# A change to a kernel

A Trainium2 kernel in raw Bass. Each change is traced through the code before it is run; then its result is given, and at the end why.

## The inputs

From the reference program:

~~~python
D_MODEL = 1024
BATCH = 1
SEQ = 512
DEPTH = 1
DEC_BATCH = 8
DEC_SEQ = 4
PAST_LEN = 1024
PAGE_SIZE = 128
HEAD_DIM = 64
CONV_CH = D_MODEL // 4
WINDOWS = (128, 512, 2048)
DILATIONS = (1, 4, 16)
N_DIL_GROUPS = len(WINDOWS)
HEADS_PER_GROUP = (D_MODEL - CONV_CH) // (N_DIL_GROUPS * HEAD_DIM)
N_ATTN_HEADS = N_DIL_GROUPS * HEADS_PER_GROUP
ATTN_WIDTH = N_ATTN_HEADS * HEAD_DIM
N_STEPS = WINDOWS[0] // DILATIONS[0]
N_KEYS = N_STEPS + 1
BLK = 128
CONV_K = 3
N_BUCKETS = 32
MAX_DISTANCE = WINDOWS[-1]
N_EXPERTS = 64
TOP_K = 8
N_ROUTE_GROUPS = 8
TOPK_GROUPS = 4
D_EXPERT = D_MODEL // 4
ROUTED_SCALE = 2.5
MOE_CHUNK = 512
RMS_EPS = 1e-6
N_PROJ = 3 * ATTN_WIDTH + 3 * CONV_CH
kernel_name = 'hymba_dilated_swa_shortconv_moe_step'
~~~

The reference program's inputs, by name, type and shape:

~~~text
x_prompt: float32 [1, 512, 1024]
x_sample: float32 [8, 4, 1024]
c_prompt: float32 [1, 1024]
c_sample: float32 [8, 1024]
cache_k_w128: float32 [1, 8, 128, 4, 64]
cache_v_w128: float32 [1, 8, 128, 4, 64]
cache_k_w512: float32 [1, 8, 512, 4, 64]
cache_v_w512: float32 [1, 8, 512, 4, 64]
cache_k_w2048: float32 [1, 8, 1024, 4, 64]
cache_v_w2048: float32 [1, 8, 1024, 4, 64]
state_conv: float32 [1, 8, 2, 256]
rel_bias: float32 [32, 12]
norm1_g: float32 [1, 1024]
norm2_g: float32 [1, 1024]
w_ada: float32 [1, 1024, 6144]
b_ada: float32 [1, 6144]
w_in: float32 [1, 1024, 3072]
q_norm_g: float32 [1, 64]
k_norm_g: float32 [1, 64]
conv_w: float32 [1, 3, 256]
w_o: float32 [1, 1024, 1024]
w_router: float32 [1, 1024, 64]
b_router: float32 [1, 64]
w_gate_e: float32 [1, 64, 1024, 256]
w_up_e: float32 [1, 64, 1024, 256]
w_down_e: float32 [1, 64, 256, 1024]
w_gate_s: float32 [1, 1024, 256]
w_up_s: float32 [1, 1024, 256]
w_down_s: float32 [1, 256, 1024]
~~~

## The kernel

This version passes the check below. Parts that the changes do not touch are left out, as marked.

~~~python
from contextlib import ExitStack
import numpy as np
import concourse.bass as bass
from concourse import mybir
F32 = mybir.dt.float32
BF16 = mybir.dt.bfloat16
I32 = mybir.dt.int32
ALU = mybir.AluOpType
ACT = mybir.ActivationFunctionType
AX = mybir.AxisListType.X
P = 128
D = 1024
# ... lines 13 to 16 left out
B = 8
T = 4
NS = B * T
NTOK = SEQ + NS
TILES = 5
SAMPLE = 4
ORDER = [4, 0, 1, 2, 3]
G = 3
# ... lines 25 to 29 left out
NE = 64
# ... lines 31 to 36 left out
EPS = 1e-6
SEC = 6 * D
ADA_W = 256
# ... lines 40 to 43 left out
RING = 3
KB = 3
VB = 7
# ... lines 47 to 54 left out
TR = NTOK + P
ET = 2
# ... lines 57 to 162 left out
def build(nc, a, out):
# ... lines 164 to 171 left out
    y_d = nc.dram_tensor("y_d", [TR, D], F32, kind="Internal").ap()
# ... lines 173 to 179 left out
    with ExitStack() as ctx:
# ... lines 181 to 208 left out
        x_t = tensor(TILES, D)
# ... lines 210 to 226 left out
        m2 = [[at(m_smp + D * (3 * s + i), D) for i in range(3)] for s in range(2)]
        h_row = [at(m_att + D * i, D) for i in range(2)]
        junk = at(m_att + 2 * D, D)
        crow = at(m_att, D, parts=1 + B)
        csig = at(m_att + D, D, parts=1 + B)
        sc_t = [at(m_att + 768 * i, 768) for i in range(2)]
# ... lines 233 to 239 left out
        def const(name, parts=P, w=None):
            o, width = CST[name]
            return cst[0:parts, o:o + (w or width)]
# ... lines 243 to 260 left out
        ss1, rs1, ss2, rs2 = (small[:, 8 * i:8 * i + TILES] for i in range(4))
# ... lines 262 to 264 left out
        h2_row = h_row
        sg = at(m_cv, 2, NTOK)
        y_row = [at(m_cv + 2 * NTOK + D * i, D) for i in range(2)]
        RW = TILES * NE
        r_sc, r_sel, r_ma, r_mr, r_m, r_g, r_pos, r_t8, r_gt, r_eq = (at(m_vr + RW * i, RW) for i in range(10))
# ... lines 270 to 286 left out
        meta = tensor(P + 8, parts=1).bitcast(I32)
        ecol = tensor(1)
# ... lines 289 to 295 left out
        pb = [ctx.enter_context(nc.psum_tensor(f"pb{i}", [P, 512], F32)) for i in range(8)]
        s_cst, s_oh, s_in, s_x = sem("s_cst"), sem("s_oh"), sem("s_in"), sem("s_x")
        s_ring = [sem(f"s_ring{i}") for i in range(RING)]
# ... lines 299 to 304 left out
        s_ss1, s_var1, s_sd1, s_rs1 = sem("s_ss1"), sem("s_var1"), sem("s_sd1"), sem("s_rs1")
# ... lines 306 to 313 left out
        s_vb = [sem(f"s_vb{i}") for i in range(VB)]
# ... lines 315 to 318 left out
        s_S, s_add, s_mx, s_ex, s_P, s_Tp, s_T, s_O, s_Oe = (sem(n) for n in (
# ... lines 320 to 322 left out
        s_ss2, s_var2, s_sd2, s_h2, s_h2p, s_h2T = (sem(n) for n in (
            "s_ss2", "s_var2", "s_sd2", "s_h2", "s_h2p", "s_h2T"))
        s_h2w = [sem(f"s_h2w{i}") for i in range(2)]
        s_yw = [sem(f"s_yw{i}") for i in range(2)]
        s_lg, s_rz, s_sc, s_su, s_sg, s_hs, s_sd_, s_ysh, s_M, s_G, s_gw, s_rank, s_ecol, s_eT, s_meta = (
            sem(n) for n in ("s_lg", "s_rz", "s_sc", "s_su", "s_sg", "s_hs", "s_sd_", "s_ysh", "s_M", "s_G", "s_gw",
                             "s_rank", "s_ecol", "s_eT", "s_meta"))
        s_zero, s_zw, s_g2 = sem("s_zero"), sem("s_zw"), sem("s_g2")
        s_oneh, s_im, s_ix, s_tp, s_xa, s_xd, s_gc, s_upg, s_up, s_si, s_he, s_dn, s_ya, s_yd, s_ixs, s_sca = (
            sem(n) for n in ("s_oneh", "s_im", "s_ix", "s_tp", "s_xa", "s_xd", "s_gc", "s_upg", "s_up", "s_si", "s_he",
                             "s_dn", "s_ya", "s_yd", "s_ixs", "s_sca"))
        s_ga = [sem(f"s_ga{i}") for i in range(ET)]
        s_wgu = [sem(f"s_wgu{i}") for i in range(ET)]
        s_wdn = [sem(f"s_wdn{i}") for i in range(ET)]
# ... lines 337 to 356 left out
        def tok(j):
            return slice(P * j, P * j + (NS if j == SAMPLE else P))
        def nt(j):
            return NS if j == SAMPLE else P
# ... lines 361 to 365 left out
        def _(eng):
            eng.dma_start(cst[:], a["k_cst"]).then_inc(s_cst, 16)
            eng.dma_start(crow[0:1, :], a["c_prompt"]).then_inc(s_in, 16)
            eng.dma_start(crow[1:1 + B, :], a["c_sample"]).then_inc(s_in, 16)
            eng.dma_start(rows19[0:16, :], a["state_conv"].rearrange("z b j c -> (z b j) c")).then_inc(s_in, 16)
            eng.dma_start(rows19[16:19, :], a["conv_w"].rearrange("z j c -> (z j) c")).then_inc(s_in, 16)
            for n, (kind, i) in enumerate(items):
# ... lines 373 to 381 left out
                if kind == "ada":
# ... lines 383 to 388 left out
                    for q, col in enumerate(cols):
                        eng.dma_start(ada_row(n, q), col.to_broadcast([1 + B, ADA_W])).then_inc(s_ring[n % RING], 16)
# ... lines 391 to 398 left out
                    src = a["w_down_s"].rearrange("z (k p) n -> p (z k) n", p=P)
                else:
                    dst = slot[:, 0:KD * FE].rearrange("p (k n) -> p k n", k=KD)
                    src = a["w_gate_s" if kind == "sgate" else "w_up_s"].rearrange("z (k p) n -> p (z k) n", p=P)
                eng.dma_start(dst, src).then_inc(s_ring[n % RING], 16)
                if n == 2:
                    for r in range(DIL):
                        eng.dma_start(x_t[:, r, :], xp[r]).then_inc(s_x, 16)
                    eng.dma_start(x_t[0:NS, SAMPLE, :], xs).then_inc(s_x, 16)
            eng.wait_ge(s_pjv, 10)
            for r in range(DIL):
                for g in range(G):
# ... lines 411 to 413 left out
            eng.dma_start(new_d[2], v_r[0:NS, SAMPLE, :]).then_inc(s_vout, 16)
            for i in range(3):
                eng.wait_ge(s_kout[i], KOUT[i])
            eng.wait_ge(s_vout, 16 * (DIL * G + 1))
            for kv, dsts in ((1, k_sample), (2, v_sample)):
                for g in range(G):
# ... lines 420 to 422 left out
            for j, tt in enumerate(ORDER):
                eng.wait_ge(s_h2, j + 1)
                eng.dma_start(h2_d[tok(tt), 0:D], h2_row[j % 2][0:nt(tt), :]).then_inc(s_h2w[j % 2], 16)
            eng.wait_ge(s_G, 1)
            for tt in range(TILES):
                eng.dma_start(h2_d[tok(tt), D:HROW], r_g[0:nt(tt), NE * tt:NE * (tt + 1)]).then_inc(s_gw, 16)
            eng.wait_ge(s_meta, 1)
            groups = eng.value_load(meta[0:1, P:P + 1], min_val=1, max_val=P // ET - 1)
            def weights(s, e, i):
                eng.wait_ge(s_up, ET * i + s + 1)
                for q, name in ((0, "w_gate_e"), (1, "w_up_e")):
                    eng.dma_start(wgu[s][:, q], a[name][0, bass.ds(e, 1)].rearrange("e (k p) f -> p (e k) f", p=P)
                                  ).then_inc(s_wgu[s], 16)
                eng.wait_ge(s_dn, 2 * (ET * i + s + 1))
                eng.dma_start(wdn[s], a["w_down_e"][0, bass.ds(e, 1)].rearrange("e (k p) n -> p (e k) n", p=P)
# ... lines 438 to 456 stand in the diff
            eng.wait_ge(s_caches, 16 * len(copies))
            eng.wait_ge(s_newrows, 16 * 6)
            eng.wait_ge(s_yout, 16 * TILES)
        @block.gpsimd
        def _(eng):
# ... lines 462 to 464 left out
            eng.dma_start(sel[:], a["k_sel"].rearrange("q (g t p) -> q g t p", g=G, t=T)).then_inc(s_oh, 16)
# ... lines 466 to 469 left out
            eng.dma_start(br[:], a["b_router"].to_broadcast([P, NE])).then_inc(s_small, 16)
# ... lines 471 to 510 left out
            def values(n):
                g, b = sc_row(n)
                if n >= VB:
                    eng.wait_ge(s_spv, n - VB + 1)
                w = KEYS[g]
                rows = v_cache[g][0, b].rearrange("(l r) h d -> l (r h d)", r=DILS[g])
                eng.dma_start(v_buf[n % VB][0:w, 0:(GW if g == 0 else D)], rows[0:w, 0:(GW if g == 0 else D)]
                              ).then_inc(s_vb[n % VB], 16)
            eng.wait_ge(s_sco, G * B)
            for n in range(VB):
# ... lines 521 to 529 stand in the diff
                eng.wait_ge(s_modw[i], 16 * ((ADA_N - ADA_1) // 4))
            for s in (1, 0):
                for i, sec in ((0, 2), (1, 4), (2, 3)):
                    for dst, src in bcast(m2[s][i], sec, s == 1):
# ... lines 534 to 539 left out
            eng.dma_start(y_d[NTOK:TR, :], zero[:, 0:D]).then_inc(s_sca, 16)
            eng.wait_ge(s_x1, 15)
            eng.wait_ge(s_ss2, TILES)
# ... lines 543 to 546 left out
            for i in range(2):
                eng.wait_ge(s_h2w[i], 16 * (3 - i))
            eng.wait_ge(s_gw, 16 * TILES)
            eng.wait_ge(s_meta, 1)
            groups = eng.value_load(meta[0:1, P:P + 1], min_val=1, max_val=P // ET - 1)
# ... lines 552 to 554 left out
            def gather(s, t):
                eng.wait_ge(s_ix, gathers)
                eng.reg_add(gathers, gathers, 1)
                eng.wait_ge(s_meta, 1)
# ... lines 559 to 563 left out
            for i in range(2):
                eng.wait_ge(s_yw[i], 16 * (3 - i))
            with eng.Fori(0, groups) as i:
                for s in range(ET):
# ... lines 568 to 576 left out
                    eng.wait_ge(s_meta, 1)
                    eng.indirect_dma_start(out=y_d, out_offset=bass.IndirectOffsetOnAxis(ap=ixs[s][:, 0:1], axis=0),
                                           in_=yo[s][:], in_offset=None, compute_op=ALU.add).then_inc(s_sca, 16)
            eng.wait_ge(s_sca, 16 * ET * groups + 16)
            for s in range(ET):
                eng.wait_ge(s_ga[s], 16 * (groups + 1))
            eng.nop().then_inc(s_all, 1)
        @block.scalar
        def _(eng):
            eng.wait_ge(s_in, 16 * 4)
            eng.activation(csig[:], crow[:], ACT.Sigmoid).then_inc(s_csig, 1)
            eng.wait_ge(s_cT, 2)
            eng.activation(cT[:], pb[6][:, 0:72], ACT.Copy).then_inc(s_smallT, 1)
            eng.activation(t19[:].rearrange("p a b -> p (a b)"), pb[6][:, 192:230], ACT.Copy).then_inc(s_smallT, 1)
            eng.wait_ge(s_x, 16 * TILES)
            eng.wait_ge(s_var1, 1)
            for j in range(TILES):
                if j:
                    eng.wait_ge(s_ss1, j)
                eng.activation(junk[0:nt(j), :], x_t[0:nt(j), j, :], ACT.Square,
                               accum_out=ss1[0:nt(j), j:j + 1]).then_inc(s_ss1, 1)
            eng.wait_ge(s_var1, 2)
            eng.activation(rs1, ss1, ACT.Sqrt).then_inc(s_sd1, 1)
            for i in range(ADA_1):
                half, c0 = 1 - ADA_W * i // D, ADA_W * i % D
                eng.wait_ge(s_each, i + 1)
                eng.activation(m1[0][half][:, c0:c0 + ADA_W], pb[6 + i % 2][:, 0:ADA_W], ACT.Copy)
                eng.activation(m1[1][half][0:NS, c0:c0 + ADA_W], pb[6 + i % 2][0:NS, ADA_W:2 * ADA_W],
                               ACT.Copy).then_inc(s_m1, 1)
            for q in range(9):
                eng.wait_ge(s_bmm, q + 1)
                if q < 5:
                    w = 512 if q < 4 else 256
                    eng.activation(bv[:, 512 * q:512 * q + w], pb[q % 4][0:G * H, 0:w], ACT.Copy).then_inc(s_bev, 1)
                else:
                    eng.activation(bs[:, SW * (q - 5):SW * (q - 4)], pb[q % 4][0:G * H, 0:SW],
                                   ACT.Copy).then_inc(s_bev, 1)
            for j, tt in enumerate(ORDER):
                for half in range(2):
                    eng.wait_ge(s_hTp, 2 * j + half + 1)
                    n = nt(tt)
                    eng.activation(hT[:, 4 * half:4 * half + 4, tok(tt)],
                                   pb[2 + half][:, 0:4 * n].rearrange("p (k n) -> p k n", k=4),
                                   ACT.Copy).then_inc(s_hT, 1)
            def qk_out(z):
                c, tt = z // 5, ORDER[z % 5]
                n = nt(tt)
                eng.wait_ge(s_qkp, z + 1)
                dst = (qT, kT)[c // 2][:, 3 * (c % 2):3 * (c % 2) + 3, tok(tt)]
# ... lines 626 to 637 left out
            for c in range(8):
                for j, tt in enumerate(ORDER if c < 6 else range(3)):
                    n = nt(tt)
                    z = 5 * c + j if c < 6 else 30 + 3 * (c - 6) + j
                    if z < 20:
# ... lines 643 to 645 left out
                        eng.activation(sq[z % 2][0:n, :], pb[z % 2][0:n, 0:PJ_W], ACT.Square).then_inc(s_sq, 1)
                        eng.wait_ge(s_var, z + 1)
                        eng.activation(ssq[z % 2][0:n, :], ssq[z % 2][0:n, :], ACT.Sqrt).then_inc(s_sd, 1)
# ... lines 649 to 664 left out
            for o in range(2):
                eng.activation(stn[:].rearrange("p g (e o n) -> p o g e n", e=2, o=2)[:, o],
                               pb[6 + o][0:NS, 0:2 * NS * G].rearrange("p (g e n) -> p g e n", g=G, e=2),
# ... lines 668 to 674 left out
            eng.activation(sp[:], sp[:], ACT.Exp, bias=snm, accum_out=szs).then_inc(s_sex, 1)
            for u in range(18):
                if u < 16:
                    eng.wait_ge(s_mx, u + 1)
                    i = u % 2
                    eng.activation(sc_t[i][:], sc_t[i][:], ACT.Exp, bias=nmx[:, i:i + 1],
                                   accum_out=zs[:, i:i + 1]).then_inc(s_ex, 1)
                if u >= 2:
                    h, r = (u - 2) // 4, (u - 2) % 4
                    hb = DH * (h % 2)
                    eng.wait_ge(s_O, u - 1)
# ... lines 686 to 696 stand in the diff
                if 1 <= u <= 16:
                    i = (u - 1) % 2
                    if u == 1:
                        eng.wait_ge(s_cout, 32)
                    eng.wait_ge(s_Tp, 2 * u - 1)
                    if u >= 3:
                        eng.wait_ge(s_O, u - 2)
                    eng.activation(pT_t[i][:, 0:512], pb[4][:, :], ACT.Copy).then_inc(s_T, 1)
                    eng.wait_ge(s_Tp, 2 * u)
                    eng.activation(pT_t[i][:, 512:768], pb[5][:, 0:256], ACT.Copy).then_inc(s_T, 1)
            eng.wait_ge(s_spv, G * B)
# ... lines 708 to 710 left out
            for j, tt in enumerate(ORDER):
                eng.wait_ge(s_x1, 10 + j + 1)
                if j:
# ... lines 714 to 721 stand in the diff
                eng.wait_ge(s_lg, j + 1)
                eng.activation(r_sc[0:nt(tt), NE * tt:NE * (tt + 1)], pb[4 + j % 2][0:nt(tt), 0:NE], ACT.Sigmoid
                               ).then_inc(s_sc, 1)
            for j, tt in enumerate(ORDER):
                n = nt(tt)
                for half in range(2):
                    eng.wait_ge(s_h2p, 2 * j + half + 1)
                    eng.activation(h2T[:, 4 * half:4 * half + 4, tok(tt)],
# ... lines 730 to 734 left out
            for f in range(2):
                eng.wait_ge(s_su, 2 * f + 1)
                eng.activation(sg[:, f, 0:SEQ], pb[4 * f][:, :], ACT.Silu)
                eng.activation(sg[:, f, SEQ:NTOK], pb[4 * f + 2][:, 0:NS], ACT.Silu).then_inc(s_sg, 1)
            for j, tt in enumerate(ORDER):
                if j >= 2:
                    eng.wait_ge(s_yw[j % 2], 16 * (j // 2))
                for half in range(2):
                    u = 2 * j + half
# ... lines 744 to 749 stand in the diff
                eng.wait_ge(s_tp, 2 * t + 1)
                eng.activation(xT[s][:, 0:4, :], pb[4][:, :].rearrange("p (k n) -> p k n", k=4), ACT.Copy
                               ).then_inc(s_xa, 1)
            x_evac(0, 0)
            eng.nop().then_inc(s_ya, 1)
            for i in range(2):
                eng.wait_ge(s_yw[i], 16 * (3 - i))
            with eng.Fori(0, groups) as i:
# ... lines 758 to 769 left out
        def _(eng):
            ident, flip = const("ident"), const("flip")
            def turn(dst, src, parts):
                return eng.transpose(dst, src, ident[0:parts, 0:parts])
            def ring_in(n):
                eng.wait_ge(s_ring[n % RING], landed[n])
# ... lines 776 to 781 left out
            turn(pb[6][:, 211:230], rows19[:, P:CC], 19).then_inc(s_cT, 1)
# ... lines 783 to 886 left out
            turn(pb[5][0:18, P:CC], csx[:, 1, :], P).then_inc(s_csT, 1)
            eng.wait_ge(s_sco, G * B)
# ... lines 889 to 895 left out
            for u in range(18):
                if u < 16:
# ... lines 898 to 902 left out
                    eng.matmul(lo[:, :], lhsT=qT[hb:hb + DH, q, tok(r)], rhs=kT[hb:hb + DH, q, 0:SEQ],
                               start=True, stop=True)
                    for g in (1, 2):
                        mm = eng.matmul(hi[:, P * (g - 1):P * g], lhsT=qT[hb:hb + DH, 2 * g + q, tok(r)],
                                        rhs=kT[hb:hb + DH, 2 * g + q, tok(r)], start=True, stop=True)
                    mm.then_inc(s_S, 1)
                if u >= 2:
                    h, r = (u - 2) // 4, (u - 2) % 4
                    hb, pt = DH * (h % 2), pT_t[u % 2]
                    eng.wait_ge(s_T, 2 * (u - 1))
# ... lines 913 to 917 left out
                    for g in (1, 2):
                        mm = eng.matmul(pb[6][hb:hb + DH, P * g:P * (g + 1)],
# ... lines 920 to 945 stand in the diff
                            q = 2 * g + hp
# ... lines 947 to 954 stand in the diff
                        for hp in range(2):
                            q = 2 * g + hp
                            o = pb[7][:, 64 * q:64 * (q + 1)].rearrange("p (s n) -> p s n", s=2)
                            pr = spT[0:w, g, 64 * hp:64 * (hp + 1)].rearrange("p (s n) -> p s n", s=2)
                            if g == 0:
                                mm = eng.matmul(o[:, :, T * b:T * (b + 1)], lhsT=v_buf[n % VB][0:w, P * hp:P * (hp + 1)],
                                                rhs=pr[:, :, T * b:T * (b + 1)], start=False, stop=(n == 23),
                                                skip_group_check=True)
                            else:
                                for t in range(T):
                                    mm = eng.matmul(o[:, :, T * b + t:T * b + t + 1],
                                                    lhsT=v_buf[n % VB][0:w, GW * t + P * hp:GW * t + P * (hp + 1)],
# ... lines 967 to 972 stand in the diff
            eng.wait_ge(s_add, 16)
            for o in range(3):
                n = ring_uses("wo", o)
                ring_in(n)
                w = ring[n % RING][:, 0:KD * WO_W[o]].rearrange("p (k n) -> p k n", k=KD)
                for j, tt in enumerate(ORDER):
# ... lines 979 to 981 left out
                    for k in range(KD):
                        mm = eng.matmul(pb[u % 2][0:nt(tt), 0:WO_W[o]], lhsT=catT[:, k, tok(tt)], rhs=w[:, k, :],
# ... lines 984 to 986 left out
            def router(j):
                tt = ORDER[j]
# ... lines 989 to 991 left out
                for k in range(KD):
                    mm = eng.matmul(pb[4 + j % 2][0:nt(tt), 0:NE], lhsT=h2T[:, k, tok(tt)], rhs=wr[:, k, :],
                                    start=(k == 0), stop=(k == KD - 1))
                mm.then_inc(s_lg, 1)
            for j, tt in enumerate(ORDER):
                n = nt(tt)
                eng.wait_ge(s_h2, j + 1)
                for k in range(KD):
                    if k % 4 == 0 and j:
                        eng.wait_ge(s_h2T, 2 * j - 1 + k // 4)
                    mm = turn(pb[2 + k // 4][:, n * (k % 4):n * (k % 4 + 1)], h2_row[j % 2][0:n, P * k:P * (k + 1)], n)
                    if k % 4 == 3:
                        mm.then_inc(s_h2p, 1)
# ... lines 1005 to 1007 left out
            n_g, n_u, n_d = (ring_uses(k, 0) for k in ("sgate", "sup", "sdown"))
            eng.wait_ge(s_wg, 15)
# ... lines 1010 to 1019 stand in the diff
                                   start=(k == 0), stop=(k == KD - 1))
                    for k in range(KD):
# ... lines 1022 to 1038 stand in the diff
                eng.nop().then_inc(s_dn, 1)
            ring_in(n_d)
            wd = ring[n_d % RING][:, 0:2 * D].rearrange("p (k n) -> p k n", k=2)
            eng.wait_ge(s_hs, 2)
            def shared_down(u):
                tt, half = ORDER[u // 2], u % 2
                if u >= 4:
                    eng.wait_ge(s_ysh, u - 3)
                for f in range(2):
# ... lines 1048 to 1060 stand in the diff
                eng.wait_ge(s_oneh, t + 1)
                for k in range(TILES):
# ... lines 1063 to 1077 stand in the diff
                    t = ET * i + s
                    eng.wait_ge(s_wgu[s], 32 * i + 32)
                    eng.wait_ge(s_xa, t + 1)
# ... lines 1081 to 1087 left out
                    eng.wait_ge(s_ix, t + 2)
                    slots(s, t + 2)
                    x_turn(1 - s, t + 1, i + 1 + s)
                    eng.wait_ge(s_he, t + 2)
                    eng.wait_ge(s_wdn[s], 16 * i + 16)
# ... lines 1093 to 1100 left out
        def _(eng):
            links = [0]
            def link(ins):
                links[0] += 1
                ins.then_inc(s_link, 1)
                eng.wait_ge(s_link, links[0])
            link(eng.memset(ss1, 1.0))
            link(eng.memset(ss2, 1.0))
            eng.wait_ge(s_csig, 1)
            eng.tensor_tensor(csig[:], csig[:], crow[:], ALU.mult).then_inc(s_cs, 1)
            eng.nop().then_inc(s_var1, 1)
            eng.wait_ge(s_smallT, 2)
            for m in range(2):
                link(eng.tensor_copy(upS[:, m, :, 0:2], t19[:, m, 0:16].rearrange("p (b j) -> p b j", j=2)))
            eng.wait_ge(s_small, 48)
            link(eng.tensor_scalar(gq[:], gq[:], DH ** -0.5, None, ALU.mult))
            eng.wait_ge(s_ss1, TILES)
            eng.tensor_scalar(ss1, ss1, 1.0 / D, EPS, ALU.mult, ALU.add).then_inc(s_var1, 1)
            eng.wait_ge(s_sd1, 1)
            link(eng.reciprocal(rs1, rs1))
            def ada_evac(i):
                n = ring_uses("ada", i)
                eng.wait_ge(s_ada, i + 1)
                if 4 <= i < ADA_1 + 4:
                    eng.wait_ge(s_each, i - 3)
                elif i >= 4:
                    eng.wait_ge(s_modw[i % 4], 16 * ((i - ADA_1) // 4))
                dst = mrow[:, i % 4, :]
                add = eng.tensor_tensor(dst, pb[4 + i % 2][0:1 + B, 0:ADA_W], ada_row(n, 0), ALU.add)
                if scale_of(i):
                    link(add)
                    add = eng.scalar_tensor_tensor(out=dst, in0=dst, scalar=1.0, in1=ada_row(n, 1), op0=ALU.add,
                                                   op1=ALU.mult)
                add.then_inc(s_mrow, 1)
            for i in range(ADA_1):
                ada_evac(i)
            eng.wait_ge(s_m1, ADA_1)
            for j, tt in enumerate(ORDER):
                n, s = nt(tt), int(tt == SAMPLE)
                if j == 2:
                    eng.wait_ge(s_tsmm, 1)
                    eng.tensor_tensor(ts[:], pb[7][:, 0:SW], const("smask"), ALU.add).then_inc(s_ts, 1)
                if j >= 2:
                    eng.wait_ge(s_hTp, 2 * j - 2)
                link(eng.scalar_tensor_tensor(out=h_row[j % 2][0:n, :], in0=x_t[0:n, tt, :], scalar=rs1[0:n, tt:tt + 1],
                                              in1=m1[s][0][0:n, :], op0=ALU.mult, op1=ALU.mult))
                eng.tensor_tensor(h_row[j % 2][0:n, :], h_row[j % 2][0:n, :], m1[s][1][0:n, :], ALU.add
                                  ).then_inc(s_h, 1)
            def score(n):
# ... lines 1150 to 1156 left out
                link(eng.tensor_tensor(prod[0:w, :].rearrange("p (t n) -> p t n", t=T), kk,
                                       q_buf[n % KB][0:w, :].rearrange("p (t n) -> p t n", t=T), ALU.mult))
# ... lines 1159 to 1162 left out
            for c in range(8):
                for j, tt in enumerate(ORDER if c < 6 else range(3)):
                    n = nt(tt)
                    z = 5 * c + j if c < 6 else 30 + 3 * (c - 6) + j
                    if z < 20:
# ... lines 1168 to 1186 left out
                        eng.tensor_tensor(rows, rows, gain, ALU.mult).then_inc(s_kn, 1)
# ... lines 1188 to 1216 left out
            for m in range(2):
# ... lines 1218 to 1225 left out
                eng.tensor_tensor(catT[:, 6 + m, 0:SEQ].rearrange("p (r l) -> p r l", r=DIL),
                                  cp[0].rearrange("p (l r) -> p r l", r=DIL),
                                  gT[:, m, 0:SEQ].rearrange("p (r l) -> p r l", r=DIL), ALU.mult).then_inc(s_conv, 1)
                eng.tensor_tensor(catT[:, 6 + m, SEQ:NTOK], cs_.rearrange("p b t -> p (b t)"), gT[:, m, SEQ:NTOK],
                                  ALU.mult).then_inc(s_conv, 1)
# ... lines 1231 to 1235 left out
            link(eng.reciprocal(srz, szs))
            eng.tensor_scalar(sp[:], sp[:], srz, None, ALU.mult).then_inc(s_sP, 1)
            def norm(u):
                i = u % 2
                eng.wait_ge(s_ex, u + 1)
                link(eng.reciprocal(rz[:, i:i + 1], zs[:, i:i + 1]))
                eng.tensor_scalar(sc_t[i][:], sc_t[i][:], rz[:, i:i + 1], None, ALU.mult).then_inc(s_P, 1)
            for u in range(16):
# ... lines 1244 to 1246 left out
                if u >= 2:
                    eng.wait_ge(s_Tp, 2 * u - 2)
                if r == 0:
                    eng.wait_ge(s_tb[h % 2], 48 * (h // 2 + 1))
                tab = tb[h % 2]
                eng.tensor_tensor(sc_t[i][:, 0:512].rearrange("p (a b) -> p a b", a=4),
                                  lo[:, :].rearrange("p (a b) -> p a b", a=4), tab[:, 3 - r:7 - r, :], ALU.add)
# ... lines 1254 to 1264 stand in the diff
                for j, tt in enumerate(ORDER):
                    u, n, s = 5 * o + j, nt(tt), int(tt == SAMPLE)
                    eng.wait_ge(s_wo, u + 1)
                    eng.tensor_tensor(wt[u % 2][0:n, 0:w], pb[u % 2][0:n, 0:w], m2[s][0][0:n, c0:c0 + w], ALU.mult
                                      ).then_inc(s_wg, 1)
# ... lines 1270 to 1292 stand in the diff
            link(eng.tensor_tensor(r3(r_sel), r3(r_sc), br[:].unsqueeze(1).to_broadcast([P, TILES, NE]), ALU.add))
            for q in range(TILES * 8):
                last = eng.max(r_t8[:, 8 * q:8 * q + 8], r_sel[:, 8 * q:8 * q + 8])
            link(last)
            t8 = r_t8.rearrange("p (q n) -> p q n", n=8)
            link(eng.tensor_tensor(r_gs, t8[:, :, 0], t8[:, :, 1], ALU.add))
# ... lines 1299 to 1305 left out
            link(eng.tensor_tensor(r3(r_eq), r3(r_eq), const("tri8").unsqueeze(1).to_broadcast([P, TILES, 64]), ALU.mult))
            link(eng.tensor_tensor(r_gt, r_gt, r_eq, ALU.add))
            link(eng.tensor_reduce(r_rank, r_gt.rearrange("p (q n) -> p q n", n=8), AX, ALU.add))
            link(eng.tensor_scalar(r_gmb, r_rank, 3.5, NEG, ALU.is_ge, ALU.mult))
# ... lines 1310 to 1314 left out
            for k in range(TILES):
                last = eng.match_replace(r_mr[:, NE * k:NE * (k + 1)], r_top[:, k, :], r_ma[:, NE * k:NE * (k + 1)], 2 * NEG)
            link(last)
            eng.tensor_tensor(r_m[:, 0:SAMPLE * NE], r_ma[:, 0:SAMPLE * NE], r_mr[:, 0:SAMPLE * NE], ALU.not_equal)
            eng.tensor_tensor(r_m[0:NS, SAMPLE * NE:RW], r_ma[0:NS, SAMPLE * NE:RW], r_mr[0:NS, SAMPLE * NE:RW],
                              ALU.not_equal).then_inc(s_M, 1)
            eng.wait_ge(s_M, 1)
            def shared_mul(f):
                eng.wait_ge(s_su, 2 * f + 2)
                eng.wait_ge(s_sg, f + 1)
                eng.tensor_tensor(hs[:, f, 0:SEQ], pb[4 * f + 1][:, :], sg[:, f, 0:SEQ], ALU.mult)
                eng.tensor_tensor(hs[:, f, SEQ:NTOK], pb[4 * f + 3][:, 0:NS], sg[:, f, SEQ:NTOK], ALU.mult
                                  ).then_inc(s_hs, 1)
            shared_mul(0)
            link(eng.tensor_tensor(r_g, r_sc, r_m, ALU.mult))
            link(eng.tensor_reduce(r_den, r3(r_g), AX, ALU.add))
            link(eng.tensor_scalar(r_den, r_den, 1e-30, None, ALU.max))
            link(eng.reciprocal(r_den, r_den))
# ... lines 1333 to 1339 stand in the diff
            for k in range(1, TILES):
                link(eng.scalar_tensor_tensor(out=r_nt, in0=r_cnt, scalar=float(P * k), in1=r_nt, op0=ALU.is_gt,
                                              op1=ALU.add))
# ... lines 1343 to 1349 stand in the diff
            link(eng.tensor_tensor(r_base, r_incl, r_nt, ALU.subtract))
# ... lines 1351 to 1360 stand in the diff
                e = eng.value_load(meta[0:1, bass.ds(t, 1)], min_val=0, max_val=NE - 1)
                for k in range(TILES):
                    last = eng.tensor_scalar(oneh[s][:, k, :], const("iota"), r_pos[:, bass.ds(e + NE * k, 1)],
                                             const("negt")[:, bass.ds(t, 1)], ALU.subtract, ALU.is_equal)
                last.then_inc(s_oneh, 1)
            def rows(s, t):
                eng.wait_ge(s_im, t + 1)
                link_rows(eng.tensor_scalar(imt[:, 0:1], pb[6][:, 2:3], const("negdummy"), const("dummy"), ALU.mult,
                                            ALU.add), 2 * t + 1)
                link_rows(eng.tensor_tensor(imt[:, 1:2], imt[:, 0:1], pb[6][:, 0:1], ALU.add), 2 * t + 2)
                eng.tensor_tensor(ix[s], imt[:, 1:2], pb[6][:, 1:2], ALU.add).then_inc(s_ix, 1)
# ... lines 1372 to 1374 left out
            def x_evac(s, t, uses):
                eng.wait_ge(s_tp, 2 * t + 2)
                eng.tensor_copy(xT[s][:, 4:8, :], pb[5][:, :].rearrange("p (k n) -> p k n", k=4)).then_inc(s_xd, 1)
                e = eng.value_load(meta[0:1, bass.ds(t, 1)], min_val=0, max_val=NE - 1)
                eng.wait_ge(s_ga[s], 16 * uses)
                if not isinstance(t, int):
                    eng.wait_ge(s_ya, t)
                eng.tensor_copy(gcol[s], xg[s][:, bass.ds(e + D, 1)]).then_inc(s_gc, 1)
            one_hot(0, 0)
            one_hot(1, 1)
            rows(0, 0)
            rows(1, 1)
            x_evac(0, 0, 1)
            eng.nop().then_inc(s_he, 1)
            eng.nop().then_inc(s_yd, 1)
            eng.tensor_copy(ixs[0], ix[0]).then_inc(s_ixs, 1)
            for i in range(2):
                eng.wait_ge(s_yw[i], 16 * (3 - i))
            with eng.Fori(0, groups) as i:
                for s in range(ET):
# ... lines 1395 to 1399 left out
                    eng.tensor_tensor(he[s], pb[1][:, 0:2 * P].rearrange("p (f n) -> p f n", f=2), sge[s], ALU.mult
# ... lines 1401 to 1404 left out
                    eng.tensor_scalar(yo[s][:, 512:D], pb[3][:, :], gcol[s], None, ALU.mult).then_inc(s_yd, 1)
# ... lines 1406 to 1408 left out
            for j, tt in enumerate(ORDER):
# ... lines 1410 to 1412 left out
                eng.tensor_tensor(yf[tt][0:n, :], yf[tt][0:n, :], x_t[0:n, tt, :], ALU.add).then_inc(s_fin, 1)
# ... lines 1414 to 1431 left out
~~~

## The check

Each version is built for the chip and then run in the instruction-level simulator with its race detector on. The run must end, and the outputs must be finite and agree with the reference within bounds. A version can fail by a data race, a semaphore race, a deadlock, NaN or inf, wrong values, a read of memory that it has not written, or a refusal by the build. The simulator fills memory that was never written with NaN and refuses most reads of bytes that still belong to an earlier tile.

## Change 1, to the kernel above

~~~diff
--- before.py
+++ after.py
@@ -438,19 +438,16 @@
                               ).then_inc(s_wdn[s], 16)
             for s in range(ET):
                 weights(s, eng.value_load(meta[0:1, s:s + 1], min_val=0, max_val=NE - 1), 0)
-            for j, tt in enumerate(ORDER):
-                eng.wait_ge(s_ysh, 2 * j + 2)
-                eng.dma_start(y_d[tok(tt), :], y_row[j % 2][0:nt(tt), :]).then_inc(s_yw[j % 2], 16)
-            with eng.Fori(1, groups + 1) as i:
+            with eng.Fori(1, groups) as i:
                 for s in range(ET):
                     weights(s, eng.value_load(meta[0:1, bass.ds(ET * i + s, 1)], min_val=0, max_val=NE - 1), i)
             for s in range(ET):
-                eng.wait_ge(s_wdn[s], 16 * (groups + 1))
+                eng.wait_ge(s_wdn[s], 16 * groups)
             eng.wait_ge(s_all, 1)
             for tt in ORDER:
                 eng.dma_start(yf[tt][0:nt(tt), :], y_d[tok(tt), :]).then_inc(s_yf[tt], 16)
             for s in range(ET):
-                eng.wait_ge(s_wgu[s], 32 * (groups + 1))
+                eng.wait_ge(s_wgu[s], 32 * groups)
             for j, tt in enumerate(ORDER):
                 eng.wait_ge(s_fin, j + 1)
                 eng.dma_start(ys if tt == SAMPLE else yp[tt], yf[tt][0:nt(tt), :]).then_inc(s_yout, 16)
@@ -521,9 +518,11 @@
                 values(n)
             eng.wait_ge(s_add, H)
             bias_table(2)
+            for n in range(VB, 2 * VB):
+                values(n)
             eng.wait_ge(s_add, 2 * H)
             bias_table(3)
-            for n in range(VB, G * B):
+            for n in range(2 * VB, G * B):
                 values(n)
             eng.wait_ge(s_spv, G * B)
             for i in range(4):
@@ -686,11 +685,11 @@
                     eng.activation(catT[hb:hb + DH, 0:6, P * r:P * (r + 1)].rearrange("p (g e) n -> p e g n", e=2)[:, h // 2],
                                    pb[6][hb:hb + DH, 0:G * P].rearrange("p (g n) -> p g n", g=G),
                                    ACT.Copy).then_inc(s_Oe, 1)
-                if u == 4:
+                if u == 1:
                     eng.wait_ge(s_sPTp, 1)
                     eng.activation(spT[:, 0:2, :], pb[7][:, 0:256].rearrange("p (a b) -> p a b", a=2), ACT.Copy)
                     eng.activation(spT[0:64, 2, :], pb[7][0:64, 256:384], ACT.Copy).then_inc(s_sPT, 1)
-                if u == 6:
+                if u == 2:
                     eng.wait_ge(s_sPTp, 2)
                     eng.activation(spT[0:NS, 3:6, :], pb[7][0:NS, 0:384].rearrange("p (a b) -> p a b", a=3),
                                    ACT.Copy).then_inc(s_sPT, 1)
@@ -714,8 +713,8 @@
                     eng.wait_ge(s_ss2, j)
                 eng.activation(junk[0:nt(tt), :], x_t[0:nt(tt), tt, :], ACT.Square,
                                accum_out=ss2[0:nt(tt), tt:tt + 1]).then_inc(s_ss2, 1)
-            eng.wait_ge(s_var2, 1)
-            eng.activation(rs2, ss2, ACT.Sqrt).then_inc(s_sd2, 1)
+                eng.wait_ge(s_var2, j + 1)
+                eng.activation(rs2[0:nt(tt), tt:tt + 1], ss2[0:nt(tt), tt:tt + 1], ACT.Sqrt).then_inc(s_sd2, 1)
             eng.wait_ge(s_rz, 1)
             def sigmoid(j):
                 tt = ORDER[j]
@@ -744,6 +743,8 @@
                     eng.wait_ge(s_sd_, u + 1)
                     eng.activation(y_row[j % 2][0:nt(tt), 512 * half:512 * half + 512], pb[YB[u % 4]][0:nt(tt), :],
                                    ACT.Copy).then_inc(s_ysh, 1)
+                eng.wait_ge(s_ysh, 2 * j + 2)
+                eng.dma_start(y_d[tok(tt), :], y_row[j % 2][0:nt(tt), :]).then_inc(s_yw[j % 2], 16)
             eng.wait_ge(s_meta, 1)
             groups = eng.value_load(meta[0:1, P:P + 1], min_val=1, max_val=P // ET - 1)
             def x_evac(s, t):
@@ -920,26 +921,17 @@
                                         lhsT=v_r[:, r, GW * g + DH * h:GW * g + DH * (h + 1)],
                                         rhs=pt[:, P * (3 + g):P * (4 + g)], start=True, stop=True)
                     mm.then_inc(s_O, 1)
-                if u == 4:
+                if u == 1:
                     eng.wait_ge(s_sP, 1)
                     for g in range(G):
                         last = turn(pb[7][0:KEYS[g], P * g:P * (g + 1)], sp[:, SOFF[g]:SOFF[g] + KEYS[g]], P)
                     last.then_inc(s_sPTp, 1)
-                if u == 6:
+                if u == 2:
                     eng.wait_ge(s_sPT, 1)
                     for g in range(G):
                         last = turn(pb[7][0:NS, P * g:P * (g + 1)], sp[:, SOFF[g] + KEYS[g]:SOFF[g] + SEG[g]], P)
                     last.then_inc(s_sPTp, 1)
-                if 1 <= u <= 16:
-                    eng.wait_ge(s_P, u)
-                    if u >= 2:
-                        eng.wait_ge(s_T, 2 * (u - 1))
-                    for m in range(6):
-                        mm = eng.matmul((pb[4][:, P * m:P * (m + 1)] if m < 4 else pb[5][:, P * (m - 4):P * (m - 3)]),
-                                        lhsT=sc_t[(u - 1) % 2][:, P * m:P * (m + 1)], rhs=flip, start=True, stop=True)
-                        if m in (3, 5):
-                            mm.then_inc(s_Tp, 1)
-                if u == 8:
+                if u == 3:
                     eng.wait_ge(s_sPT, 2)
                     for g in range(G):
                         for hp in range(2):
@@ -947,8 +939,8 @@
                             eng.matmul(pb[7][:, 64 * q:64 * (q + 1)], lhsT=v_r[0:NS, SAMPLE, P * q:P * (q + 1)],
                                        rhs=spT[0:NS, 3 + g, 64 * hp:64 * (hp + 1)], start=(q == 0), stop=False,
                                        skip_group_check=True)
-                if 8 <= u < 16:
-                    for n in range(3 * (u - 8), 3 * (u - 7)):
+                if 3 <= u < 15:
+                    for n in range(2 * (u - 3), 2 * (u - 2)):
                         g, b = sc_row(n)
                         w = KEYS[g]
                         eng.wait_ge(s_vb[n % VB], 16 * (n // VB + 1))
@@ -967,6 +959,15 @@
                                                     rhs=pr[:, :, T * b + t:T * b + t + 1], start=False, stop=(n == 23),
                                                     skip_group_check=True)
                         mm.then_inc(s_spv, 1)
+                if 1 <= u <= 16:
+                    eng.wait_ge(s_P, u)
+                    if u >= 2:
+                        eng.wait_ge(s_T, 2 * (u - 1))
+                    for m in range(6):
+                        mm = eng.matmul((pb[4][:, P * m:P * (m + 1)] if m < 4 else pb[5][:, P * (m - 4):P * (m - 3)]),
+                                        lhsT=sc_t[(u - 1) % 2][:, P * m:P * (m + 1)], rhs=flip, start=True, stop=True)
+                        if m in (3, 5):
+                            mm.then_inc(s_Tp, 1)
             eng.wait_ge(s_Oe, 16)
             eng.wait_ge(s_sO, 2)
             eng.wait_ge(s_conv, 4)
@@ -1010,10 +1011,24 @@
             eng.wait_ge(s_h2T, 2 * TILES)
             ring_in(n_g)
             ring_in(n_u)
+            upper, ones = const("upper"), const("ones")
+            def ranks():
+                eng.wait_ge(s_M, 1)
+                eng.wait_ge(s_hs, 1)
+                for k in range(TILES):
+                    for j in range(k + 1):
+                        eng.matmul(pb[3][:, NE * k:NE * (k + 1)], lhsT=upper if j == k else ones,
+                                   rhs=r_m[:, NE * j:NE * (j + 1)], start=(j == 0), stop=(j == k))
+                for j in range(TILES):
+                    mm = eng.matmul(pb[3][:, RW:RW + NE], lhsT=ones, rhs=r_m[:, NE * j:NE * (j + 1)],
+                                    start=(j == 0), stop=(j == TILES - 1))
+                mm.then_inc(s_rank, 1)
             for f in range(2):
                 if f:
                     eng.wait_ge(s_sc, TILES)
                 for q, n in ((0, n_g), (1, n_u)):
+                    if f and q:
+                        ranks()
                     w = ring[n % RING][:, 0:KD * FE].rearrange("p (k n) -> p k n", k=KD)
                     for k in range(KD):
                         eng.matmul(pb[4 * f + q][:, :], lhsT=w[:, k, P * f:P * (f + 1)], rhs=h2T[:, k, 0:SEQ],
@@ -1022,17 +1037,8 @@
                         mm = eng.matmul(pb[4 * f + q + 2][:, 0:NS], lhsT=w[:, k, P * f:P * (f + 1)],
                                         rhs=h2T[:, k, SEQ:NTOK], start=(k == 0), stop=(k == KD - 1))
                     mm.then_inc(s_su, 1)
-            eng.wait_ge(s_M, 1)
-            eng.wait_ge(s_hs, 1)
-            upper, ones = const("upper"), const("ones")
-            for k in range(TILES):
-                for j in range(k + 1):
-                    eng.matmul(pb[3][:, NE * k:NE * (k + 1)], lhsT=upper if j == k else ones,
-                               rhs=r_m[:, NE * j:NE * (j + 1)], start=(j == 0), stop=(j == k))
-            for j in range(TILES):
-                mm = eng.matmul(pb[3][:, RW:RW + NE], lhsT=ones, rhs=r_m[:, NE * j:NE * (j + 1)],
-                                start=(j == 0), stop=(j == TILES - 1))
-            mm.then_inc(s_rank, 1)
+            eng.wait_ge(s_ecol, 1)
+            turn(pb[3][0:1, RW:RW + P], ecol[:], P).then_inc(s_eT, 1)
             for s in range(ET):
                 eng.nop().then_inc(s_up, 1)
                 eng.nop().then_inc(s_dn, 1)
@@ -1048,13 +1054,6 @@
                     mm = eng.matmul(pb[YB[u % 4]][0:nt(tt), :], lhsT=hs[:, f, tok(tt)], rhs=wd[:, f, 512 * half:512 * half + 512],
                                     start=(f == 0), stop=(f == 1))
                 mm.then_inc(s_sd_, 1)
-            for u in range(4):
-                shared_down(u)
-            eng.wait_ge(s_ecol, 1)
-            turn(pb[7][0:1, 0:P], ecol[:], P).then_inc(s_eT, 1)
-            for u in range(4, 10):
-                shared_down(u)
-            eng.wait_ge(s_ysh, 10)
             eng.wait_ge(s_meta, 1)
             groups = eng.value_load(meta[0:1, P:P + 1], min_val=1, max_val=P // ET - 1)
             def slots(s, t):
@@ -1063,15 +1062,20 @@
                     mm = eng.matmul(pb[6][:, 0:3], lhsT=oneh[s][:, k, :], rhs=slotb[:, 3 * k:3 * k + 3],
                                     start=(k == 0), stop=(k == TILES - 1))
                 mm.then_inc(s_im, 1)
+            for u in range(10):
+                shared_down(u)
+                if u == 5:
+                    slots(0, 0)
+                if u == 7:
+                    eng.wait_ge(s_ix, 1)
+                    slots(1, 1)
+            eng.wait_ge(s_ysh, 10)
             def x_turn(s, t, uses):
                 eng.wait_ge(s_ga[s], 16 * uses)
                 for k in range(KD):
                     mm = turn(pb[4 + k // 4][:, P * (k % 4):P * (k % 4 + 1)], xg[s][:, P * k:P * (k + 1)], P)
                     if k % 4 == 3:
                         mm.then_inc(s_tp, 1)
-            slots(0, 0)
-            eng.wait_ge(s_ix, 1)
-            slots(1, 1)
             x_turn(0, 0, 1)
             with eng.Fori(0, groups) as i:
                 for s in range(ET):
@@ -1254,11 +1258,26 @@
                 eng.tensor_tensor(sc_t[i][:, 512:768].rearrange("p (a b) -> p a b", a=2),
                                   hi[:, 0:256].rearrange("p (a b) -> p a b", a=2), tab[:, 7:9, :], ALU.add
                                   ).then_inc(s_add, 1)
+                if u:
+                    norm(u - 1)
                 eng.wait_ge(s_add, u + 1)
                 eng.tensor_reduce(nmx[:, i:i + 1], sc_t[i][:], AX, ALU.max, negate=True).then_inc(s_mx, 1)
-                if u:
-                    norm(u - 1)
             norm(15)
+            def second_norm(j):
+                tt = ORDER[j]
+                n, s = nt(tt), int(tt == SAMPLE)
+                eng.wait_ge(s_ss2, j + 1)
+                eng.tensor_scalar(ss2[0:n, tt:tt + 1], ss2[0:n, tt:tt + 1], 1.0 / D, EPS, ALU.mult, ALU.add
+                                  ).then_inc(s_var2, 1)
+                eng.wait_ge(s_sd2, j + 1)
+                link(eng.reciprocal(rs2[0:n, tt:tt + 1], rs2[0:n, tt:tt + 1]))
+                if j >= 2:
+                    eng.wait_ge(s_h2p, 2 * j - 2)
+                    eng.wait_ge(s_h2w[j % 2], 16 * (j // 2))
+                link(eng.scalar_tensor_tensor(out=h2_row[j % 2][0:n, :], in0=x_t[0:n, tt, :], scalar=rs2[0:n, tt:tt + 1],
+                                              in1=m2[s][1][0:n, :], op0=ALU.mult, op1=ALU.mult))
+                eng.tensor_tensor(h2_row[j % 2][0:n, :], h2_row[j % 2][0:n, :], m2[s][2][0:n, :], ALU.add
+                                  ).then_inc(s_h2, 1)
             eng.wait_ge(s_m2, 16 * 3 * (T + 1))
             for o in range(3):
                 c0, w = sum(WO_W[:o]), WO_W[o]
@@ -1270,23 +1289,14 @@
                     eng.wait_ge(s_wg, u + 1)
                     eng.tensor_tensor(x_t[0:n, tt, c0:c0 + w], x_t[0:n, tt, c0:c0 + w], wt[u % 2][0:n, 0:w], ALU.add
                                       ).then_inc(s_x1, 1)
-            eng.wait_ge(s_ss2, TILES)
-            eng.tensor_scalar(ss2, ss2, 1.0 / D, EPS, ALU.mult, ALU.add).then_inc(s_var2, 1)
+                    if u in (12, 13):
+                        second_norm(u - 12)
             eng.wait_ge(s_vout, 16 * (DIL * G + 1))
             link(eng.memset(r_m, 0.0))
             eng.memset(r_sc, 0.0).then_inc(s_rz, 1)
-            eng.wait_ge(s_sd2, 1)
-            link(eng.reciprocal(rs2, rs2))
+            for j in range(2, TILES):
+                second_norm(j)
             link(eng.tensor_copy(slotb[:, 0:15], const("slot")[:, 0:15]))
-            for j, tt in enumerate(ORDER):
-                n, s = nt(tt), int(tt == SAMPLE)
-                if j >= 2:
-                    eng.wait_ge(s_h2p, 2 * j - 2)
-                    eng.wait_ge(s_h2w[j % 2], 16 * (j // 2))
-                link(eng.scalar_tensor_tensor(out=h2_row[j % 2][0:n, :], in0=x_t[0:n, tt, :], scalar=rs2[0:n, tt:tt + 1],
-                                              in1=m2[s][1][0:n, :], op0=ALU.mult, op1=ALU.mult))
-                eng.tensor_tensor(h2_row[j % 2][0:n, :], h2_row[j % 2][0:n, :], m2[s][2][0:n, :], ALU.add
-                                  ).then_inc(s_h2, 1)
             eng.wait_ge(s_sc, TILES)
             def r3(v):
                 return v.rearrange("p (k n) -> p k n", k=TILES)
@@ -1333,7 +1343,6 @@
             link(eng.tensor_scalar(r_den, r_den, 2.5, None, ALU.mult))
             eng.tensor_tensor(r3(r_g), r3(r_g), r_den.unsqueeze(2).to_broadcast([P, TILES, NE]), ALU.mult
                               ).then_inc(s_G, 1)
-            shared_mul(1)
             eng.wait_ge(s_rank, 1)
             link(eng.tensor_copy(r_cnt, pb[3][:, RW:RW + NE]))
             link(eng.tensor_scalar(r_nt, r_cnt, 0.0, None, ALU.is_gt))
@@ -1343,7 +1352,7 @@
             link(eng.tensor_tensor_scan(r_incl, const("ones")[:, 0:NE], r_nt, 0.0, ALU.mult, ALU.add))
             link(eng.tensor_scalar(r_cmp, r_incl, const("iotacol"), None, ALU.is_le))
             link(eng.tensor_reduce(ecol[:], r_cmp, AX, ALU.add))
-            eng.tensor_scalar(ecol[:], ecol[:], float(NE - 1), None, ALU.min).then_inc(s_ecol, 1)
+            link(eng.tensor_scalar(ecol[:], ecol[:], float(NE - 1), None, ALU.min))
             link(eng.tensor_scalar(fpair, const("iota", parts=1), float(ET), r_incl[0:1, NE - 1:NE], ALU.mult, ALU.is_lt))
             link(eng.tensor_reduce(fcnt[:], fpair, AX, ALU.add))
             link(eng.tensor_copy(meta[0:1, P:P + 1], fcnt[:]))
@@ -1351,10 +1360,12 @@
             link(eng.tensor_scalar(r_base, r_base, float(P), 1.0, ALU.mult, ALU.add))
             link(eng.tensor_tensor(r3(r_pos), pb[3][:, 0:RW].rearrange("p (k n) -> p k n", k=TILES),
                                    r_base.unsqueeze(1).to_broadcast([P, TILES, NE]), ALU.add))
+            eng.nop().then_inc(s_ecol, 1)
             link(eng.tensor_tensor(r_pos, r_pos, r_m, ALU.mult))
             link(eng.tensor_scalar(r_pos, r_pos, -1.0, None, ALU.add))
             eng.wait_ge(s_eT, 1)
-            eng.tensor_copy(meta[0:1, 0:P], pb[7][0:1, 0:P]).then_inc(s_meta, 1)
+            eng.tensor_copy(meta[0:1, 0:P], pb[3][0:1, RW:RW + P]).then_inc(s_meta, 1)
+            shared_mul(1)
             eng.wait_ge(s_meta, 1)
             groups = eng.value_load(meta[0:1, P:P + 1], min_val=1, max_val=P // ET - 1)
             def one_hot(s, t):
~~~

### Trace

1. Hunks in order.
- Sync: the `y_d` writes leave. The weight loop runs to `groups`, and the final waits on `s_wdn`/`s_wgu` drop by one use.
- Gpsimd: `values(7..13)` move between `bias_table(2)` and `bias_table(3)`.
- Scalar: the `spT` copies move to u=1 and u=2. The second norm's Sqrt becomes per tile inside the Square loop, touching `ss2`, `rs2`, `s_var2`, `s_sd2`. The `y_d` DMAs arrive on this queue.
- Tensor: the `sp` turns move to u=1 and 2. The sample PV moves to u=3..14, two items each, with the flips last. `ranks()` moves inside the shared expert, the `ecol` turn goes to pb[3], and `slots` is interleaved with `shared_down`.
- Vector: `norm(u-1)` moves before the max. `second_norm(j)` is called at u=12 and 13 and then for j=2..4. `shared_mul(1)` comes later, and `s_ecol` is raised by a nop after the pb[3] reads.

2. Weight loop. Do the consumers find enough weights? Tensor waits `s_wgu[s]` at `32 * i + 32` and `s_wdn[s]` at `16 * i + 16` for i up to groups-1. That needs 32·groups and 16·groups. Sync loads i=0 before the loop and 1..groups-1 inside it, which gives exactly those counts. The final waits match.

3. `y_d` writes on scalar. For j=0, `eng.wait_ge(s_ysh, 2 * j + 2)` needs 2, and the two activations just above supply it. For j=2, the reuse of `y_row[0]` waits `s_yw[0]` at 16, the DMA of j=0. At most one DMA per semaphore is in flight. Totals are 48 and 32, which `16 * (3 - i)` expects.

4. Sample values. Can gpsimd and tensor block each other?
- Item n=7 is used at tensor u=6. `values(7)` needs `s_add` 4 (vector u=3) and `s_spv` 1 (tensor u=3), both earlier.
- `values(13)` needs `s_spv` 7, which comes at u=6.
- `bias_table(3)` then needs `s_add` 8, and its table is first used at vector u=12.
- `values(14)` needs `s_spv` 8, also from u=6, and is used at u=10. `values(23)` needs 17, which u=11 gives, and is used at u=14.

No cycle arises here.

5. `spT`. At u=1 tensor waits `s_sP` and turns into pb[7]. Scalar copies after `s_sPTp` 1. At u=2 tensor waits `s_sPT` 1 before overwriting pb[7], and at u=3 it waits `s_sPT` 2 before the accumulation starts. The bank is ordered. The first `spT` write now precedes `eng.wait_ge(s_cout, 32)`; the placement of `spT` is left out, so overlap with that DMA's source cannot be judged.

6. Softmax order. In vector u=1, `norm(0)` waits `s_ex` 1. Scalar gives that in u=0 from `s_mx` 1, which vector raised in u=0. Tensor's flips at u=1 wait `s_P` 1, and vector u=2 waits `s_Tp` 2. In the middle, at u=8, `norm(7)` waits `s_ex` 8, which needs only `s_mx` 8 from vector u=7. At the end, `norm(15)` follows the loop. This progresses.

7. Second norm, the first two tiles. Scalar j=0 waits `s_x1` 11, squares, raises `s_ss2` to 1 and waits `s_var2` 1. Vector at u=12 calls `second_norm(0)`: `s_ss2` 1 is met, it raises `s_var2` to 1, scalar's Sqrt raises `s_sd2` to 1, and `s_h2` reaches 1. At u=13 the same happens for j=1, with `s_h2` 2. Neither call waits on `s_h2p`.

8. Second norm, j=2. After the loop vector runs the memsets and enters `second_norm(2)`. Scalar j=2 has `s_x1` 13, raises `s_ss2` to 3 and waits `s_var2` 3. Vector gives it, and `s_sd2` reaches 3. Then vector waits `s_h2p` at 2·2-2 = 2 and `s_h2w[0]` at 16. Tensor's tile 0 has `if k % 4 == 0 and j:` false, so it turns both halves without waiting on `s_h2T`, and `s_h2p` is 2. Sync sends row 0. This call ends.

9. Second norm, j=3. Scalar squares tile j=3 (`s_ss2` 4) and waits `s_var2` 4. Vector raises it, scalar raises `s_sd2` to 4, and vector goes on to `eng.wait_ge(s_h2p, 2 * j - 2)`, which is 4. Who supplies the third and fourth increments? Tensor at j=1, but its first turn there waits `s_h2T` at 2·1-1+0 = 1. That evacuation is scalar's `eng.activation(h2T[:, 4 * half:4 * half + 4, tok(tt)],` after `eng.wait_ge(s_h2p, 2 * j + half + 1)`. Its increment line is left out, but the activation itself is printed, after the whole Square loop and after `eng.wait_ge(s_rz, 1)`.

10. Can scalar leave the Square loop first? After Sqrt j=3 it goes to j=4: `s_x1` 15 is met, the Square raises `s_ss2` to 5, and it then stops at `eng.wait_ge(s_var2, j + 1)`, which is 5. The only fifth increment comes from `second_norm(4)` on vector, which follows `second_norm(3)` in program order. Vector is held in `second_norm(3)` at `s_h2p` 4.
- Vector waits for tensor's second tile.
- Tensor waits for scalar's first evacuation.
- Scalar waits for vector's fifth variance.

The three form a closed cycle that no timing can break.

11. Is there another source for any of the three?
- `s_var2` is raised only in `second_norm`; the old single increment was removed.
- `s_h2p` is raised only by tensor's turns.
- The h2T copies of pb[2] and pb[3] are scalar's for both halves.

In the old order `s_var2` needed one increment, taken before any `h2_row` was made, so scalar reached the evacuations freely. The removed arrangement is what kept the cycle open.

12. Remaining places, briefly.
- `ranks()` waits `s_hs` 1, so the f=0 contents of pb[3] have been read. `s_rank` precedes the f=1, q=1 matmuls, and `shared_mul(1)` comes after the metadata, so vector does not wait on them before its rank work.
- The `ecol` turn uses columns 320..447 of pb[3], inside 512. It follows `s_ecol`, raised after the linked reads of that bank.
- `slots(0, 0)` at u=5 writes pb[6] while `shared_down` uses `YB`. That list is left out.
- `second_norm` writes `h2_row` while `wt` is still in use. The place of `wt` is left out too.

13. Ranking. The unseen placements (`spT`, `wt`, `YB`) give only possible faults. The cycle in steps 9 and 10 rests on printed waits and program order, and it occurs on every schedule, before the router. The forecast is that the run will stop with scalar at `s_var2` 5, vector at `s_h2p` 4 and tensor at `s_h2T` 1.

Verdict before the run: it deadlocks (chance of passing: 3 in 100).

### Result

The version deadlocked.

~~~text
DeadlockException: Deadlock detected!
simulate(): machine quiescent with 41 timeline(s) still parked — deadlock:
  core 0 I-1134: parked on SemWait { wait: SyncWait { sync_type: semaphore, id: 194, ant_name: Some("s_var2"), wait_mode: sem_ge_imm, wait_value: Some(5), wait_reg: None }, receive_overhead_ns: 8 }
  core 0 I-198: parked on SemWait { wait: SyncWait { sync_type: semaphore, id: 196, ant_name: Some("s_h2"), wait_mode: sem_ge_imm, wait_value: Some(4), wait_reg: None }, receive_overhead_ns: 0 }
  core 0 I-2786: parked on SemWait { wait: SyncWait { sync_type: semaphore, id: 198, ant_name: Some("s_h2T"), wait_mode: sem_ge_imm, wait_value: Some(1), wait_reg: None }, receive_overhead_ns: 29 }
[cut]
~~~

## Trying a fix

Steps 9 and 10 found it. The message shows `s_var2` 5 (scalar), `s_h2T` 1 (tensor) and `s_h2` 4, which fits sync's row DMA; vector's `s_h2p` 4 lies in the cut part. A repair must supply all variances before any row that needs an evacuation.

~~~diff
--- before.py
+++ after.py
@@ -1272,4 +1272,7 @@
                 eng.wait_ge(s_sd2, j + 1)
                 link(eng.reciprocal(rs2[0:n, tt:tt + 1], rs2[0:n, tt:tt + 1]))
+            def second_rows(j):
+                tt = ORDER[j]
+                n, s = nt(tt), int(tt == SAMPLE)
                 if j >= 2:
                     eng.wait_ge(s_h2p, 2 * j - 2)
@@ -1292,4 +1295,5 @@
                     if u in (12, 13):
                         second_norm(u - 12)
+                        second_rows(u - 12)
             eng.wait_ge(s_vout, 16 * (DIL * G + 1))
             link(eng.memset(r_m, 0.0))
@@ -1297,4 +1301,6 @@
             for j in range(2, TILES):
                 second_norm(j)
+            for j in range(2, TILES):
+                second_rows(j)
             link(eng.tensor_copy(slotb[:, 0:15], const("slot")[:, 0:15]))
             eng.wait_ge(s_sc, TILES)
~~~

Vector now raises `s_var2` to 5 with no wait on `s_h2p`, so scalar leaves the Square loop and evacuates for tensor before vector asks for `s_h2p` 4. Each `s_sd2` wait still precedes the next variance, so no count runs ahead, and the `rs2` columns are disjoint. The risk is a fault hidden until now: the left-out places of `spT`, `wt` and `YB`, or the router and slot code that never ran. Chance of passing: 66 in 100.

The patched version passed the check.

The pass confirms that the patch cures the deadlock, and that the rest of change 1 passes this check with it; no hunk was tested alone, and the patched version was not run on a chip. It gives up starting row 2 before the variances of tiles 3 and 4. The forecast's "evacuates for tensor before vector asks for `s_h2p` 4" is false: vector may ask first and wait. In the patched order the variances must come first, not the evacuations. The sentence "A repair must supply all variances before any row that needs an evacuation" is also too strong: letting scalar evacuate tile 0 before it waits for `s_var2` 5 would break the same cycle (not tried).

## Why change 1 failed

The rule that decides the case: a wait can be met only if its increment does not itself come, through program order and the waits of the engines, after that wait. It follows from the code's waits and program order. The Trainium skill's page on debugging hangs names unsatisfiable semaphore waits as a cause, so a chip would hang too (not run). In the first kernel a single `s_var2` increment preceded every row.

The trace in hindsight. The trace's forecast was right. Steps 9 and 10 decided it, by carrying the tile loop to j=3 and j=4; step 11 ruled out another supplier, and all three hold. Step 9 rested on a left-out increment line for `s_h2T`, which the parked I-2786 supports. Steps 5 and 12 left open the placements of `spT` and `wt` and the contents of `YB`. The patched version keeps the early `spT` copies, rows 0 and 1 at u=12 and u=13, and `slots` among the `shared_down` calls, so none of these doubts failed the check.

To carry over. When a one-time statistic is split per tile and joined to a step that waits for downstream buffers, run the loop past the two-buffer depth and check that the engine that frees those buffers does not first wait, directly or through another engine, for an increment that the joined step gives only after they are freed.
